# A change to a kernel

A Trainium2 kernel in raw Bass. Each change is traced through the code before it is run; then its result is given, and at the end why.

## The inputs

From the reference program:

~~~python
D_MODEL = 1024
BATCH = 1
SEQ = 256
DEPTH = 1
DEC_BATCH = 1
DEC_SEQ = 2048
PAST_LEN = 128
GRID_W = 64
EPS = 1e-6
N_HEADS = 8
N_KV_HEADS = 2
HEAD_DIM = 64
D_ATTN = N_HEADS * HEAD_DIM
D_KV = N_KV_HEADS * HEAD_DIM
Q_BLOCK = 128
ROPE_THETA = 10000.0
SSM_HEADS = 8
SSM_HEAD_DIM = 64
D_SSM = SSM_HEADS * SSM_HEAD_DIM
SSM_STATE = 64
SSM_GROUPS = 2
CONV_K = 5
CHUNK = 128
D_XBC = D_SSM + 2 * SSM_GROUPS * SSM_STATE
D_MIX = D_ATTN + D_SSM
D_IN_PROJ = D_ATTN + 2 * D_KV + D_SSM + D_XBC + 2 * SSM_HEADS
N_EGROUPS = 4
EXPERTS_PER_GROUP = 8
N_EXPERTS = N_EGROUPS * EXPERTS_PER_GROUP
TOP_K = 2
D_EXPERT = 512
MOE_BLOCK = 128
N_MOD = 6
kernel_name = "hymba_axial_gqa_bissd_hmoe_encoder"
~~~

The reference program's inputs, by name, type and shape:

~~~text
x_prompt: float32 [1, 256, 1024]
x_sample: float32 [1, 2048, 1024]
c_prompt: float32 [1, 1024]
c_sample: float32 [1, 1024]
w_ada: float32 [1, 1024, 6144]
b_ada: float32 [1, 6144]
norm1_g: float32 [1, 1024]
w_in: float32 [1, 1024, 2064]
q_norm_g: float32 [1, 64]
k_norm_g: float32 [1, 64]
attn_out_g: float32 [1, 512]
conv_w: float32 [1, 5, 1, 768]
conv_b: float32 [1, 768]
a_log: float32 [1, 2, 8]
dt_bias: float32 [1, 2, 8]
d_skip: float32 [1, 8]
ssm_norm_g: float32 [1, 512]
w_out: float32 [1, 1024, 1024]
norm2_g: float32 [1, 1024]
w_rg: float32 [1, 1024, 4]
b_rg: float32 [1, 4]
w_re: float32 [1, 4, 1024, 8]
b_re: float32 [1, 4, 8]
w1: float32 [1, 32, 1024, 512]
w3: float32 [1, 32, 1024, 512]
w2: float32 [1, 32, 512, 1024]
final_g: float32 [1024]
~~~

## The kernel

This version passes the check below. Parts that the changes do not touch are left out, as marked.

~~~python
# ... lines 1 to 3 stand in the diff
import concourse.bass as bass
from concourse import mybir
F32 = mybir.dt.float32
I32 = mybir.dt.int32
F32R = mybir.dt.float32r
ALU = mybir.AluOpType
ACT = mybir.ActivationFunctionType
AX = mybir.AxisListType
P = 128
D = 1024
KC = D // P
# ... lines 15 to 18 left out
ST = 256
NST = T // ST
HD = 64
NH, NKV = 8, 2
NQK = NH + NKV
GRID_W = 64
THETA = 10000.0
SSM_H, SSM_G, SSM_N = 8, 2, 64
D_SSM = 512
D_XBC = D_SSM + 2 * SSM_G * SSM_N
XC = D_XBC // P
TAPS = 5
# ... lines 31 to 36 stand in the diff
NE = NG * EG
# ... lines 38 to 44 stand in the diff
def wait_alone(eng, sem, value, passed):
    if isinstance(value, int):
        wait(eng, sem, value)
    else:
        eng.wait_ge(sem, value)
        eng.sem_inc(passed, 1)
class Tally:
    def __init__(self, eng, sem):
        self.eng, self.sem, self.base, self.n = eng, sem, 0, 0
    def done(self, instruction):
        instruction.then_inc(self.sem, 1)
        self.n += 1
    def link(self, instruction):
        self.done(instruction)
        self.eng.wait_ge(self.sem, self.base + self.n)
    def here(self):
        return self.base + self.n
    def at(self, base):
# ... lines 63 to 68 stand in the diff
        def sb(name, shape, dt=F32):
            return ctx.enter_context(nc.sbuf_tensor(name, shape, dt))
# ... lines 71 to 92 stand in the diff
            for src in ("c_prompt", "c_sample", "norm1_g", "norm2_g", "conv_w", "conv_b", "attn_out_g", "ssm_norm_g"):
                n = math.prod(I[src].shape) // P
                flat = I[src]
# ... lines 96 to 98 left out
                sp.dma_start(rows[at:at + n, :], flat.rearrange("(r p) -> r p", p=P)).then_inc(rows_in, 16)
# ... lines 100 to 114 stand in the diff
            gp.memset(S["empty_slots"][:, :, 0], 0).then_inc(zeroed, 1)
            gp.memset(S["empty_slots"][:, :, 1], 2 * T).then_inc(zeroed, 1)
            gp.wait_ge(zeroed, 3)
            gp.memset(S["kT1"][HD:HD + 1, :, :].bitcast(F32), 1.0).then_inc(zeroed, 1)
            gp.wait_ge(zeroed, 4)
            gp.dma_start(R["row_ids"].rearrange("(p b) o -> p b o", p=P), S["empty_slots"][:, :, :]).then_inc(zero_out, 16)
# ... lines 121 to 173 stand in the diff
        for u in range(2):
# ... lines 175 to 177 left out
def input_phase(nc, I, S, R):
    ctx = ExitStack()
    with ctx:
        def sb(name, shape, dt=F32):
# ... lines 182 to 191 stand in the diff
        qr = sb("qk_rotated", [P, 2, NQK * HD])
        hst = sb("head_stat", [P, 2, 3, NQK])
        rope = sb("rope_tables", [P, S_SAMPLE // P, 2, HD // 2])
        gain = sb("qk_gain", [P, NQK, HD])
# ... lines 196 to 201 left out
        ps_x = ctx.enter_context(nc.psum_tensor("ps_x", [P, KC, P], F32))
        ps_q = ctx.enter_context(nc.psum_tensor("ps_qT", [P, NH, P], F32))
# ... lines 204 to 213 stand in the diff
        q_turned, k_turned, q_staged, k_kept = sem("q_turned"), sem("k_turned"), sem("q_staged"), sem("k_kept")
        conv_ready, tail_ready = sem("conv_ready"), sem("tail_ready")
        act_own, dve_own = sem("act_own"), sem("dve_own")
        block = ctx.enter_context(nc.Block())
        conv_rows = R["conv"].rearrange("(c p) t -> p c t", p=P)
# ... lines 219 to 230 stand in the diff
                sp.dma_start(gain[:, h0:h0 + n, :], src).then_inc(consts_in, 16)
# ... lines 232 to 238 stand in the diff
                    sp.dma_start(R["z"][rows, :], zs[:, j, :]).then_inc(z_out[j], 16)
                    wait_alone(sp, q_staged, s * 2 + j + 1, S["passed"])
                    sp.dma_start(R["qT"][:, :, rows], qTs[:, :, :]).then_inc(q_out, 16)
# ... lines 242 to 257 left out
            gp.memset(tail[:, :, :], 0.0).then_inc(pool_zero, 1)
# ... lines 259 to 265 stand in the diff
                own.link(act.activation(xhat[:, j, :], x[:, j, :], ACT.Square, accum_out=stat[:, j, 0:1]))
                own.link(act.activation(stat[:, j, 1:2], stat[:, j, 0:1], ACT.Ln, scale=1.0 / D, bias=S["eps"][:, :]))
                own.link(act.activation(stat[:, j, 2:3], stat[:, j, 1:2], ACT.Exp, scale=-0.5))
                act.activation(xhat[:, j, :], x[:, j, :], ACT.Identity, scale=stat[:, j, 2:3]).then_inc(xhat_ready, 1)
# ... lines 270 to 280 left out
            def head_rms(s, j):
                act.wait_ge(var_ready, s * 2 + j + 1)
                own.link(act.activation(hst[:, j, 1, :], hst[:, j, 0, :], ACT.Ln, scale=1.0 / HD, bias=S["eps"][:, :]))
                act.activation(hst[:, j, 2, :], hst[:, j, 1, :], ACT.Exp, scale=-0.5).then_inc(rms_ready, 1)
            def take_z(s, j):
# ... lines 286 to 296 stand in the diff
                    head_rms(s, j)
                    take_z(s, j)
                    if not (isinstance(s, int) and s == NST - 1):
# ... lines 300 to 308 left out
        def _(pe):
            w = S["w_in"]
            def turn_x(s, j):
                pe.wait_ge(xhat_ready, s * 2 + j + 1)
                wait(pe, n1_ready, s * 2 + j)
                for k in range(KC):
                    last = nc.tensor.transpose(ps_x[:, k, :], xhat[:, j, k * P:(k + 1) * P], S["ident"][:, :])
                last.then_inc(x_turned, 1)
            def project(p, j, r, parts):
                at = 0
                for c0, n in parts:
                    for k in range(KC):
                        last = nc.tensor.matmul(ps_o[:, r, at:at + n], n1T[:, p, k, j * P:(j + 1) * P], w[:, k, c0:c0 + n],
                                                start=(k == 0), stop=(k == KC - 1))
                    at += n
                last.then_inc(proj[r], 1)
            def project_xbc(s, p, r):
                for c in range(2):
                    c0 = C_XBC + (2 * r + c) * P
# ... lines 328 to 331 left out
            def turn_qk(s, j):
                wait_alone(pe, qr_ready, s * 2 + j + 1, S["passed"])
                wait_alone(pe, q_staged, s * 2 + j, S["passed"])
                for h in range(NH):
                    last = nc.tensor.transpose(ps_q[0:HD, h, :], qr[:, j, h * HD:(h + 1) * HD], S["ident"][:, :])
                last.then_inc(q_turned, 1)
                wait_alone(pe, k_kept, s * 2 + j, S["passed"])
# ... lines 339 to 358 stand in the diff
                pe.wait_ge(k_taken, s * 2 + 2)
# ... lines 360 to 366 left out
        def _(dve):
            own = Tally(dve, dve_own)
            split = Tally(dve, kq_own)
            PROLOGUE, FIRST, STEP = 1, 17, 13
# ... lines 371 to 378 stand in the diff
# ... lines 379 to 391 left out
                parts = [rot[:, n, :].rearrange("p (h a d) -> p h a d", h=NQK, a=2) for n in range(4)]
# ... lines 393 to 398 left out
            def keep_qk(s, j):
# ... lines 400 to 404 left out
                cols = bass.ds(s * ST + j * P, P)
# ... lines 406 to 423 left out
# ... lines 424 to 431 stand in the diff
                split.at(s * 4)
# ... lines 433 to 451 left out
def query_tiles(eng, n):
    for t in range(2 if n > 2 else 0):
        yield t, t
    if n > 4:
        with eng.Fori(1, n // 2 - 1) as i:
            for u in range(2):
# ... lines 458 to 464 stand in the diff
    GQ = NH // NKV
    W = GQ * P
    PART = min(512, KT * P)
    H = KT * P // PART
# ... lines 469 to 475 stand in the diff
    AFTER_LAST = range(NS, NS + D_OUT)
    ctx = ExitStack()
    with ctx:
        def sb(name, shape, dt=F32):
            return ctx.enter_context(nc.sbuf_tensor(f"{name}_{g}", shape, dt))
        def sem(name):
            return ctx.enter_context(nc.semaphore(f"{name}_{g}"))
# ... lines 483 to 485 left out
# ... lines 486 to 492 stand in the diff
# ... lines 493 to 495 left out
        ps_m = ctx.enter_context(nc.psum_tensor(f"ps_max_{g}", [P, 2, 512], F32))
        ps_s = ctx.enter_context(nc.psum_tensor(f"ps_scores_{g}", [P, 2, 1024], F32))
# ... lines 498 to 500 left out
        scores, exp_done, pv_done, acc_done = (sem(n) for n in ("scores", "exp_done", "pv_done", "acc_done"))
# ... lines 502 to 518 left out
        def _(sp):
            def load(dst, t, hi, done):
                rows = slice(0, HD) if hi else slice(HD, P)
# ... lines 522 to 529 left out
# ... lines 530 to 535 stand in the diff
                    load_q(t + 1, 1 - p)
                if not (isinstance(t, int) and t >= NQ - 2):
# ... lines 538 to 543 left out
            sp.wait_ge(o_taken, NQ * NKV)
# ... lines 545 to 550 stand in the diff
            def maximum(t, p, n):
                h, part = divmod(n, H)
# ... lines 553 to 556 left out
                k0 = first * P + part * PART
# ... lines 558 to 562 left out
                    last = nc.tensor.matmul(ps_m[HD:HD + 1, h // 4, (h % 4) * P:(h % 4 + 1) * P], nm[:, p, h:h + 1], S["ident"][:, :],
                                            start=(h % 4 == 0), stop=(h % 4 == 3), skip_group_check=True)
# ... lines 565 to 604 left out
            for t, p in query_tiles(pe, NQ):
                for n in range(NS):
# ... lines 607 to 611 left out
                    if n == ROW_STEP and not is_last(t):
# ... lines 613 to 618 stand in the diff
                act.wait_ge(row_ready, t + 1)
                act.activation(ql[HD:HD + 1, p, :, :], ps_m[HD:HD + 1, :, :].rearrange("p b (h n) -> p (b h) n", n=P), ACT.Copy).then_inc(q_ready, 1)
# ... lines 621 to 643 left out
        def _(dve):
# ... lines 645 to 680 left out
            nc.vector.tensor_tensor(fold[:, :], S["ident"][:, 0:HD], S["ident"][:, HD:P], ALU.add).then_inc(fold_ready, 1)
            for n in range(NM):
                maximum(0, 0, n)
            for t, p in query_tiles(dve, NQ):
                for n in range(NS):
# ... lines 686 to 688 left out
# ... lines 689 to 694 stand in the diff
def ssm_phase(nc, I, S, R):
    ctx = ExitStack()
    H, N2, W = SSM_H, 2 * SSM_H, D_SSM
    GW = W // SSM_G
    HG = SSM_H // SSM_G
    ACS, EA, DT, DTDE, CD = range(5)
    with ctx:
        def sb(name, shape, dt=F32):
            return ctx.enter_context(nc.sbuf_tensor(name, shape, dt))
        def sem(name):
            return ctx.enter_context(nc.semaphore(name))
        xb = S["x_and_B"][:, :].rearrange("p (c t) -> p c t", c=XC - 1)
        cT, stats, stb, y, masks = S["cT"], S["stats"], S["back_states"], S["y"], S["masks"]
        bias = sb("dt_bias_row", [P, N2])
# ... lines 709 to 731 left out
        xs_ready, sacs_ready, sm_ready, turned, xt_ready, cbm_ready, cbd_ready = (sem(n) for n in ("xs_ready", "sacs_ready", "sm_ready", "turned", "xt_ready", "cbm_ready", "cbd_ready"))
# ... lines 733 to 762 left out
                nc.gpsimd.tensor_tensor(sacs[:, :, :], S["ident"][:, :].rearrange("p (o n) -> p o n", o=1).to_broadcast([P, N2, P]),
                                        stats[:, bass.ds(c, 1), ACS, :].rearrange("p o h -> p (o h)").rearrange("p (h o) -> p h o", o=1).to_broadcast([P, N2, P]),
                                        ALU.mult).then_inc(sacs_ready, 1)
# ... lines 766 to 851 left out
                    nc.tensor.transpose(b_x[:, n * P:(n + 1) * P], xs[:, p, n, :], S["ident"][:, :])
                wait(pe, cbm_ready, c)
                nc.tensor.transpose(b_c[:, 0:P], xs[:, p, 4, :], S["ident"][:, :])
# ... lines 855 to 944 left out
            def weights(c, p, d):
                dve.wait_ge(cbm_ready, c + 1)
                dve.wait_ge(e_ready, c * 2 + d + 1)
                v4 = e[:, p, d].rearrange("p (g k) n -> p g k n", g=SSM_G)
                m4 = cbm[:, p, d].rearrange("p g (o n) -> p g o n", o=1).to_broadcast([P, SSM_G, HG, P])
                nc.vector.tensor_tensor(v4, v4, m4, ALU.mult).then_inc(g_ready, 1)
# ... lines 951 to 991 left out
    ctx = ExitStack()
    H, W = SSM_H, D_SSM
    GW, HG = W // SSM_G, SSM_H // SSM_G
    EA, CD = 1, 4
    SLOTS, PARTS = 4, 3
    with ctx:
        def sb(name, shape, dt=F32):
            return ctx.enter_context(nc.sbuf_tensor(name, shape, dt))
        def sem(name):
            return ctx.enter_context(nc.semaphore(name))
# ... lines 1002 to 1092 left out
    ctx = ExitStack()
    with ctx:
        def sb(name, shape, dt=F32):
            return ctx.enter_context(nc.sbuf_tensor(name, shape, dt))
        def sem(name):
            return ctx.enter_context(nc.semaphore(name))
# ... lines 1099 to 1115 left out
        ps_m = ctx.enter_context(nc.psum_tensor("ps_mixT", [P, KC, P], F32))
# ... lines 1117 to 1120 left out
        m_in, x_in, h_out, n2_out = ([sem(f"{n}{j}") for j in range(2)] for n in ("m_in", "res_in", "h_out", "n2_out"))
# ... lines 1122 to 1124 left out
        act_own, dve_own = sem("act_own_o"), sem("dve_own_o")
# ... lines 1126 to 1192 left out
                    last = nc.tensor.transpose(ps_m[:, k, :], m[:, p, k * P:(k + 1) * P], S["ident"][:, :])
# ... lines 1194 to 1198 left out
                    last = nc.tensor.transpose(ps_n[:, k, :], n2[:, p, k * P:(k + 1) * P], S["ident"][:, :])
                last.then_inc(n_turned, 1)
            def project(t, p):
                pe.wait_ge(mT_ready, t + 1)
                wait(pe, o_taken, t)
                for n in range(2):
                    for k in range(KC):
                        last = nc.tensor.matmul(ps_o[:, n * 512:(n + 1) * 512], mT[:, p, k, :], w[:, k, n * 512:(n + 1) * 512],
                                                start=(k == 0), stop=(k == KC - 1))
                last.then_inc(o_ready, 1)
# ... lines 1209 to 1278 left out
def load_weights(sp, I, S, e, j, names, done):
    for name in names:
        src = I[name][0, bass.ds(e, 1), :, :].rearrange("o (k p) n -> p (o k) n", p=P)
        n = D if name == "w2" else DE
        dst = S["w2"][:, j, :] if name == "w2" else S["w13"][:, j, ("w1", "w3").index(name), :]
        sp.dma_start(dst.rearrange("p (k n) -> p k n", n=n), src).then_inc(done, 16)
def route_phase(nc, I, S, R):
# ... lines 1286 to 1291 stand in the diff
        def sem(name):
            return ctx.enter_context(nc.semaphore(name))
# ... lines 1294 to 1309 left out
# ... lines 1310 to 1315 stand in the diff
            sem(n) for n in ("route_in", "route_chain", "route_act", "route_both", "route_counted", "slots_ready", "ids_ready", "tables_ready"))
        scattered = S["pool_dma"]["scattered"]
# ... lines 1318 to 1320 left out
        def _(sp):
# ... lines 1322 to 1332 stand in the diff
                gp.iota(ids[:, k, :, 0], [[P, NT]], base=0, channel_multiplier=1).then_inc(ids_ready, 1)
# ... lines 1334 to 1348 left out
        def _(pe):
            pe.wait_ge(loaded, 48)
            pe.wait_ge(both, 3)
            for n in range(2):
                part = big[:, 3, n * HT:(n + 1) * HT, :].rearrange("p c e -> p (c e)")
# ... lines 1354 to 1359 stand in the diff
            V = nc.vector
# ... lines 1361 to 1393 left out
            L(V.tensor_tensor(S["weights"][:, 1, :], S["weights"][:, 0, :], g1[:, 6, :], ALU.mult))
# ... lines 1395 to 1452 left out
# ... lines 1453 to 1458 stand in the diff
    MB = MAX_BLOCKS
    PIECES, RING, PW = 12, 3, 2048
    UP_END, DOWN_END = (3, 7), (9, 11)
    with ctx:
        def sb(name, shape, dt=F32):
            return ctx.enter_context(nc.sbuf_tensor(name, shape, dt))
        def sem(name):
            return ctx.enter_context(nc.semaphore(name))
# ... lines 1467 to 1481 left out
        ps_x = ctx.enter_context(nc.psum_tensor("ps_blockT", [P, KC // 2, P], F32))
# ... lines 1483 to 1486 left out
        xg_in, y_out = ([S["pool_dma"][f"{n}{j}"] for j in range(2)] for n in ("xg_in", "y_out"))
        idx_ready, didx_ready, yb_free = sem("idx_ready"), sem("didx_ready"), sem("yb_free")
        hi_done, lo_done, used, up_split, down_split = (sem(n) for n in ("w_hi_done", "w_lo_done", "w_used", "up_split", "down_split"))
        turned, xh_done, xl_done, sg_ready, h_ready, h_turned, hh_done, hl_done, y_taken = (
            sem(n) for n in ("block_turned", "xh_done", "xl_done", "sg_ready", "eh_ready", "h_turned", "hh_done", "hl_done", "y_taken"))
# ... lines 1492 to 1521 left out
# ... lines 1522 to 1529 stand in the diff
                gp.indirect_dma_start(xg[:, j, :], None, R["n2"], bass.IndirectOffsetOnAxis(ap=idx[:, j, 0:1], axis=0)).then_inc(xg_in[j], 16)
            def scatter(b, j, turn):
                nc.gpsimd.tensor_copy(didx[:, j, :].rearrange("p (a o) -> p a o", a=1), table[:, bass.ds(b, 1), :]).then_inc(didx_ready, 1)
# ... lines 1533 to 1537 left out
# ... lines 1538 to 1553 stand in the diff
            def turn(b, j, r, i):
                pe.wait_ge(xg_in[j], i * 16 + 16)
                wait(pe, xl_done, b * 2 + r)
                for k in range(KC // 2):
                    c0 = (r * KC // 2 + k) * P
                    last = nc.tensor.transpose(ps_x[:, k, :], xg[:, j, c0:c0 + P], S["ident"][:, :])
# ... lines 1560 to 1583 left out
                    last = nc.tensor.transpose(ps_h[:, c, :], hb[:, j, c * P:(c + 1) * P], S["ident"][:, :])
# ... lines 1585 to 1744 left out
    ctx = ExitStack()
    with ctx:
        def sb(name, shape, dt=F32):
            return ctx.enter_context(nc.sbuf_tensor(name, shape, dt))
        def sem(name):
            return ctx.enter_context(nc.semaphore(name))
# ... lines 1751 to 1761 left out
        ws_ready, a_ready, summed, gated, res_ready, st_ready, inv_ready, o_ready, act_own = (
            sem(n) for n in ("ws_ready", "a_ready", "summed", "gated", "res_ready", "st_ready_c", "inv_ready_c", "o_ready_c", "act_own_c"))
# ... lines 1764 to 1815 left out
            def weights(t, p, turn):
                wait(dve, summed, t - 2)
                dve_w = S["weights"][:, :, bass.ds(t, 1)].rearrange("p k o -> p (k o)")
                nc.vector.tensor_scalar(ws[:, p, :], dve_w, 1.0, None, ALU.mult).then_inc(ws_ready, 1)
# ... lines 1820 to 1839 left out
def clear_released(nc):
    numbers = sorted(nc.released_uncleared_semaphores)
    with nc.Block() as block:
        @block.gpsimd
        def _(gp):
            first = previous = numbers[0]
            for n in numbers[1:] + [None]:
                if n != previous + 1:
                    gp.sem_clear(range(first, previous + 1))
                    first = n
                previous = n if n is not None else previous
def program(nc, I, O):
    R = {name: nc.dram_tensor(f"scratch_{name}", shape, dt).ap() for name, shape, dt in (
        ("mod", (2, 6 * D), F32), ("qT", (P, NH, T), F32), ("z", (T, 512), F32), ("conv", (D_XBC, CONV_W), F32),
        ("mix", (T, D), F32), ("h", (T, D), F32), ("n2", (T, D), F32),
        ("y", (2 * T, D), F32), ("row_ids", (P * TABLE_BLOCKS, 2), I32))}
    S = {}
    keep = ExitStack()
    with keep:
        def sb(name, shape, dt=F32, stack=keep):
            S[name] = stack.enter_context(nc.sbuf_tensor(name, shape, dt))
        S["passed"] = keep.enter_context(nc.semaphore("passed"))
        S["pool_dma"] = {n: keep.enter_context(nc.semaphore(n)) for n in (
            "zero_out", "scattered", "xg_in0", "xg_in1", "y_out0", "y_out1")}
# ... lines 1864 to 1871 stand in the diff
        with mixer:
# ... lines 1873 to 1885 stand in the diff
            S["w_out"] = S["x_and_B"][:, 0:KC * D].rearrange("p (k n) -> p k n", k=KC)
            S["w_out_loaded"] = out.enter_context(nc.semaphore("w_out_loaded"))
# ... lines 1888 to 1897 left out
        sb("weights", [P, 2, NT])
# ... lines 1899 to 1932 left out
    I = {name: nc.dram_tensor(f"in_{name}", a.shape, mybir.dt.from_np(a.dtype), kind="ExternalInput").ap()
         for name, a in arrays.items()}
# ... lines 1935 to 1939 left out
~~~

## The check

Each version is built for the chip and then run in the instruction-level simulator with its race detector on. The run must end, and the outputs must be finite and agree with the reference within bounds. A version can fail by a data race, a semaphore race, a deadlock, NaN or inf, wrong values, a read of memory that it has not written, or a refusal by the build. The simulator fills memory that was never written with NaN and refuses most reads of bytes that still belong to an earlier tile.

## Change 1, to the kernel above

~~~diff
--- before.py
+++ after.py
@@ -1,3 +1,4 @@
+import itertools
 import math
 from contextlib import ExitStack
 import numpy as np
@@ -31,6 +32,7 @@
 EPS = 1e-6
 C_Q, C_KV, C_Z, C_XBC, C_DT = 0, 512, 768, 1280, 2048
 D_PROJ = 2064
+W_IN_PARTS = ([(C_Q, 512)], [(C_KV, 256), (C_DT, 16)], [(C_Z, 512)], [(C_XBC, D_XBC)])
 CONV_BASE = (4, 268)
 CONV_W = CONV_BASE[1] + S_SAMPLE
 NG, EG = 4, 8
@@ -38,7 +40,9 @@
 DE = 512
 FC = DE // P
 MAX_BLOCKS = 2 * T // P + NE
-TABLE_BLOCKS = MAX_BLOCKS + 2
+MOD_FIRST, MOD_LAST, MOD_PART = 2 * D, 5 * D, 512
+MOD_SIDE = 3
+TABLE_BLOCKS = MAX_BLOCKS + 4
 def wait(eng, sem, value):
     if not (isinstance(value, int) and value <= 0):
         eng.wait_ge(sem, value)
@@ -63,6 +67,10 @@
         self.base, self.n = base, 0
 def rows_of(vector, n, length, offset=0):
     return bass.AP(tensor=vector.tensor, offset=offset, ap=[[0, n], [1, length]])
+def mod_cols(start, j):
+    return slice(start + j * MOD_PART, start + (j + 1) * MOD_PART)
+def side_rows(j):
+    return slice(j % MOD_SIDE * 32, j % MOD_SIDE * 32 + 2)
 def setup_phase(nc, I, S, R):
     ctx = ExitStack()
     with ctx:
@@ -71,22 +79,28 @@
         def sem(name):
             return ctx.enter_context(nc.semaphore(name))
         NV = 16 + 8 + 8 + TAPS * XC + XC + 4 + 4
+        HALF, SIDES = MOD_PART // 2, 2
         rows = sb("small_rows", [NV, P])
-        mrows = sb("mod_rows96", [96, P])
         sig = sb("c_sigmoid", [P, 16])
-        csilu = sb("c_silu", [P, 8, 2])
-        wada = sb("w_ada_tiles", [P, 3, KC, 512])
-        bada = sb("b_ada_rows", [2, 6 * D])
-        mrow = sb("mod_row", [2, 2, 512])
-        psum = ctx.enter_context(nc.psum_tensor("ps_setup", [P, 4, 512], F32))
+        csilu, x, xhat, stat, n1T = S["csilu"], S["x"], S["xhat"], S["norm_stat"], S["n1T"]
+        NJ = MOD_FIRST // MOD_PART
+        wada = sb("w_ada_tiles", [P, 3, KC, MOD_PART])
+        mod = sb("b_ada_and_mod", [P, NJ, HALF])
+        ps_c = ctx.enter_context(nc.psum_tensor("ps_cols", [P, 512], F32))
+        ps_m = ctx.enter_context(nc.psum_tensor("ps_mod", [P, 2, 512], F32))
+        ps_t = ctx.enter_context(nc.psum_tensor("ps_mod_cols", [P, 512], F32))
+        ps_x = ctx.enter_context(nc.psum_tensor("ps_x_first", [P, 2, KC, P], F32))
         rows_in, w_in_sem = sem("rows_in"), [sem(f"wada_in{n}") for n in range(3)]
+        bada_in = sem("b_ada_in")
         cols_ready, cols_done, silu_ready = sem("cols_ready"), sem("cols_done"), sem("silu_ready")
         sig_ready = sem("sig_ready")
-        mod_ready, mod_done, mod_out = sem("mod_ready"), sem("mod_done"), [sem("mod_out0"), sem("mod_out1")]
-        mrows_in, mcols_ready, act_done = sem("mrows_in"), sem("mcols_ready"), sem("act_done")
-        zeroed, zero_out, dve_s = sem("zeroed"), S["pool_dma"]["zero_out"], sem("dve_setup")
-        NJ = 6 * D // 512
+        mod_ready, mod_done, mod_turned = sem("mod_ready"), sem("mod_done"), sem("mod_turned")
+        act_own, affine_ready = sem("act_setup"), sem("norm_affine_ready")
+        zeroed, zero_out = sem("zeroed"), S["pool_dma"]["zero_out"]
         block = ctx.enter_context(nc.Block())
+        turned = [b[:, P:P + KC * 2].rearrange("p (j c g) -> p j c g", c=2, g=2) for b in (ps_c, ps_t)]
+        def side(h):
+            return slice(h * 32, h * 32 + 2)
         @block.sync
         def _(sp):
             at = 0
@@ -100,15 +114,24 @@
                 at += n
             assert at == NV
             sp.dma_start(S["ident"][:, :], I["const_ident"]).then_inc(rows_in, 16)
-            sp.dma_start(bada[:, :], rows_of(I["b_ada"], 2, 6 * D)).then_inc(rows_in, 16)
             wv = I["w_ada"].rearrange("l (k p) n -> p (l k) n", p=P)
-            for j in range(NJ):
+            def load_ada(j):
                 if j >= 3:
                     sp.wait_ge(mod_ready, j - 2)
-                sp.dma_start(wada[:, j % 3], wv[:, :, j * 512:(j + 1) * 512]).then_inc(w_in_sem[j % 3], 16)
-                if j == 2:
-                    wi = I["w_in"].rearrange("l (k p) n -> p (l k) n", p=P)
-                    sp.dma_start(S["w_in"][:, :, :], wi).then_inc(S["w_in_loaded"], 16)
+                sp.dma_start(wada[:, j % 3], wv[:, :, mod_cols(0, j)]).then_inc(w_in_sem[j % 3], 16)
+            load_ada(0)
+            for h in range(SIDES):
+                src = bass.AP(tensor=I["b_ada"].tensor, offset=h * HALF, ap=[[0, 2], [MOD_PART, NJ], [1, HALF]])
+                sp.dma_start(mod[side(h), :, :], src).then_inc(bada_in, 16)
+            for j in range(2):
+                sp.dma_start(x[:, j, :], I["x_prompt"][0, j * P:(j + 1) * P, :]).then_inc(S["x_in"][j], 16)
+            for j in range(1, NJ):
+                load_ada(j)
+            wi = I["w_in"].rearrange("l (k p) n -> p (l k) n", p=P)
+            for n, parts in enumerate(W_IN_PARTS):
+                for c0, width in parts:
+                    sp.dma_start(S["w_in"][:, :, c0:c0 + width], wi[:, :, c0:c0 + width]).then_inc(S["w_in_loaded"][n], 16)
+            sp.dma_start(S["w_ada_ahead"][:, :, :], wv[:, 0:KC // 2, mod_cols(MOD_FIRST, 0)]).then_inc(S["ada_ahead_in"], 16)
         @block.gpsimd
         def _(gp):
             gp.memset(S["eps"][:, :], EPS).then_inc(zeroed, 1)
@@ -121,53 +144,76 @@
             gp.wait_ge(zero_out, 16)
         @block.tensor
         def _(pe):
-            pe.wait_ge(rows_in, 16 * 10)
-            nc.tensor.transpose(psum[:, 0, 0:NV], rows[:, :], S["ident"][0:NV, 0:NV]).then_inc(cols_ready, 1)
+            def turn_x(j):
+                pe.wait_ge(S["xhat_ready"], j + 1)
+                for k in range(KC):
+                    last = nc.tensor.transpose(ps_x[:, j, k, :], xhat[:, j, k * P:(k + 1) * P], S["ident"][:, :])
+                last.then_inc(S["x_turned"], 1)
+            def modulate(j):
+                pe.wait_ge(w_in_sem[j % 3], 16 * (j // 3 + 1))
+                wait(pe, mod_done, SIDES * (j - 1))
+                for k in range(KC):
+                    for h in range(SIDES):
+                        last = nc.tensor.matmul(ps_m[side(h), j % 2, 0:HALF], csilu[:, k, :], wada[:, j % 3, k, h * HALF:(h + 1) * HALF],
+                                                start=(k == 0), stop=(k == KC - 1))
+                last.then_inc(mod_ready, 1)
+            def turn_mod(j):
+                pe.wait_ge(mod_done, SIDES * (j + 1))
+                for r in range(MOD_PART // P):
+                    h, c = divmod(r, HALF // P)
+                    last = nc.tensor.transpose(turned[h][:, j, c, :], mod[side(h), j, c * P:(c + 1) * P],
+                                               S["ident"][side(h), side(h)])
+                last.then_inc(mod_turned, 1)
+            pe.wait_ge(rows_in, 16 * 9)
+            nc.tensor.transpose(ps_c[:, 0:NV], rows[:, :], S["ident"][0:NV, 0:NV]).then_inc(cols_ready, 1)
             pe.wait_ge(silu_ready, 1)
             for j in range(NJ):
-                pe.wait_ge(w_in_sem[j % 3], 16 * (j // 3 + 1))
-                if j >= 2:
-                    pe.wait_ge(mod_done, j - 1)
-                for k in range(KC):
-                    last = nc.tensor.matmul(psum[0:2, 1 + j % 2, :], csilu[:, k, :], wada[:, j % 3, k, :],
-                                            start=(k == 0), stop=(k == KC - 1))
-                last.then_inc(mod_ready, 1)
-            pe.wait_ge(mrows_in, 16)
-            nc.tensor.transpose(psum[:, 3, 0:96], mrows[:, :], S["ident"][0:96, 0:96]).then_inc(mcols_ready, 1)
+                modulate(j)
+                if j > 0:
+                    turn_mod(j - 1)
+                if j >= NJ - 2:
+                    turn_x(j - (NJ - 2))
+            turn_mod(NJ - 1)
         @block.scalar
         def _(act):
+            own = Tally(act, act_own)
             act.wait_ge(cols_done, 1)
             act.activation(sig[:, :], S["cols"][:, 0:16], ACT.Sigmoid).then_inc(sig_ready, 1)
-            for j in range(NJ):
-                act.wait_ge(mod_done, j + 1)
-                act.dma_start(R["mod"][:, j * 512:(j + 1) * 512], mrow[:, j % 2, :]).then_inc(mod_out[j % 2], 16)
-            act.wait_ge(mod_out[0], 16 * (NJ // 2))
-            act.wait_ge(mod_out[1], 16 * (NJ // 2))
-            act.dma_start(mrows[:, :], R["mod"].rearrange("g (r p) -> (g r) p", p=P)).then_inc(mrows_in, 16)
+            act.wait_ge(zeroed, 1)
+            for j in range(2):
+                act.wait_ge(S["x_in"][j], 16)
+                own.link(act.activation(xhat[:, j, :], x[:, j, :], ACT.Square, accum_out=stat[:, j, 0:1]))
+                own.link(act.activation(stat[:, j, 1:2], stat[:, j, 0:1], ACT.Ln, scale=1.0 / D, bias=S["eps"][:, :]))
+                own.link(act.activation(stat[:, j, 2:3], stat[:, j, 1:2], ACT.Exp, scale=-0.5))
+                act.activation(xhat[:, j, :], x[:, j, :], ACT.Identity, scale=stat[:, j, 2:3]).then_inc(S["xhat_ready"], 1)
         @block.vector
         def _(dve):
-            own = Tally(dve, dve_s)
             dve.wait_ge(cols_ready, 1)
-            nc.vector.tensor_copy(S["cols"][:, :], psum[:, 0, 0:NV]).then_inc(cols_done, 1)
+            nc.vector.tensor_copy(S["cols"][:, :], ps_c[:, 0:NV]).then_inc(cols_done, 1)
             dve.wait_ge(cols_done, 1)
             dve.wait_ge(sig_ready, 1)
             nc.vector.tensor_tensor(csilu[:, :, :].rearrange("p k g -> p g k"),
                                     S["cols"][:, 0:16].rearrange("p (g k) -> p g k", g=2),
                                     sig[:, :].rearrange("p (g k) -> p g k", g=2), ALU.mult).then_inc(silu_ready, 1)
+            dve.wait_ge(bada_in, 16 * SIDES)
             for j in range(NJ):
                 dve.wait_ge(mod_ready, j + 1)
-                if j >= 2:
-                    dve.wait_ge(mod_out[j % 2], 16 * (j // 2))
-                nc.vector.tensor_tensor(mrow[:, j % 2, :], psum[0:2, 1 + j % 2, :],
-                                        bada[:, j * 512:(j + 1) * 512], ALU.add).then_inc(mod_done, 1)
-            dve.wait_ge(mcols_ready, 1)
-            mv = psum[:, 3, 0:96].rearrange("p (g m k) -> p g m k", g=2, m=6)
-            for n, (shift, scale, gain) in enumerate(((0, 1, 16), (3, 4, 24))):
-                for g in range(2):
-                    own.link(nc.vector.tensor_scalar(S["nscale"][:, n, g, :], mv[:, g, scale, :], 1.0, None, ALU.add))
-                    own.link(nc.vector.tensor_tensor(S["nscale"][:, n, g, :], S["nscale"][:, n, g, :],
-                                                     S["cols"][:, gain:gain + 8], ALU.mult))
-                    own.link(nc.vector.tensor_copy(S["nshift"][:, n, g, :], mv[:, g, shift, :]))
+                for h in range(SIDES):
+                    nc.vector.tensor_tensor(mod[side(h), j, :], ps_m[side(h), j % 2, 0:HALF], mod[side(h), j, :], ALU.add).then_inc(mod_done, 1)
+            dve.wait_ge(mod_turned, NJ)
+            columns = lambda a, h: a.rearrange("p (j h c) -> p h j c", j=2, h=SIDES)[:, h]
+            for h, g in itertools.product(range(SIDES), range(2)):
+                shift, scale = (turned[h][:, n * 2:n * 2 + 2, :, g] for n in range(2))
+                nc.vector.tensor_copy(columns(S["nshift"][:, g, :], h), shift).then_inc(affine_ready, 1)
+                nc.vector.scalar_tensor_tensor(columns(S["nscale"][:, g, :], h), scale, 1.0, columns(S["cols"][:, 16:24], h),
+                                               ALU.add, ALU.mult).then_inc(affine_ready, 1)
+            dve.wait_ge(affine_ready, 4 * SIDES)
+            for j in range(2):
+                dve.wait_ge(S["x_turned"], j + 1)
+                for k in range(KC):
+                    last = nc.vector.tensor_scalar(n1T[:, 0, k, j * P:(j + 1) * P], ps_x[:, j, k, :], S["nscale"][:, 0, k:k + 1],
+                                                   S["nshift"][:, 0, k:k + 1], ALU.mult, ALU.add)
+                last.then_inc(S["n1_ready"], 1)
 def steps(eng):
     yield 0, 0, 0
     with eng.Fori(0, (NST - 3) // 2) as i:
@@ -182,10 +228,7 @@
             return ctx.enter_context(nc.sbuf_tensor(name, shape, dt))
         def sem(name):
             return ctx.enter_context(nc.semaphore(name))
-        x = sb("x_tiles", [P, 2, D])
-        xhat = sb("xhat", [P, 2, D])
-        stat = sb("norm_stat", [P, 2, 3])
-        n1T = sb("n1T", [P, 2, KC, ST])
+        x, xhat, stat, n1T = S["x"], S["xhat"], S["norm_stat"], S["n1T"]
         qk = sb("qk_raw", [P, 2, NQK * HD])
         qn = sb("qk_norm", [P, 2, NQK * HD])
         rot = sb("rotary_parts", [P, 4, NQK * HD // 2])
@@ -204,10 +247,10 @@
         ps_k = ctx.enter_context(nc.psum_tensor("ps_kT", [P, 4, P], F32))
         ps_o = ctx.enter_context(nc.psum_tensor("ps_proj", [P, 3, 512], F32))
         consts_in, pool_zero = sem("consts_in"), sem("pool_zero")
-        x_in, z_out = ([sem(f"{n}{j}") for j in range(2)] for n in ("x_in", "z_out"))
+        x_in, z_out = S["x_in"], [sem(f"z_out{j}") for j in range(2)]
         q_out = sem("q_out")
         conv_stored, tail_stored, kq_own = sem("conv_stored"), sem("tail_stored"), sem("qk_split")
-        xhat_ready, x_turned, n1_ready = sem("xhat_ready"), sem("x_turned"), sem("n1_ready")
+        xhat_ready, x_turned, n1_ready = S["xhat_ready"], S["x_turned"], S["n1_ready"]
         proj = [sem(f"proj_ready{r}") for r in range(3)]
         q_taken, k_taken, z_staged, raw_ready = sem("q_taken"), sem("k_taken"), sem("z_staged"), sem("raw_ready")
         var_ready, rms_ready, qr_ready = sem("head_var_ready"), sem("head_rms_ready"), sem("qr_ready")
@@ -219,12 +262,10 @@
         SAMPLE_STEPS = range(1, NST)
         @block.sync
         def _(sp):
-            def load_x(s, g):
+            def load_x(s):
                 for j in range(2):
-                    src = I["x_sample"][0, bass.ds((s - 1) * ST + j * P, P), :] if g else I["x_prompt"][0, j * P:(j + 1) * P, :]
                     wait_alone(sp, xhat_ready, s * 2 - 1 + j, S["passed"])
-                    sp.dma_start(x[:, j, :], src).then_inc(x_in[j], 16)
-            load_x(0, 0)
+                    sp.dma_start(x[:, j, :], I["x_sample"][0, bass.ds((s - 1) * ST + j * P, P), :]).then_inc(x_in[j], 16)
             sp.dma_start(rope[:, :, :, :], I["const_rope"]).then_inc(consts_in, 16)
             for h0, n, name in ((0, NH, "q_norm_g"), (NH, NKV, "k_norm_g")):
                 src = bass.AP(tensor=I[name].tensor, offset=0, ap=[[0, P], [0, n], [1, HD]])
@@ -232,7 +273,7 @@
             for s, p, g in steps(sp):
                 last = isinstance(s, int) and s == NST - 1
                 if not last:
-                    load_x(s + 1, 1)
+                    load_x(s + 1)
                 for j in range(2):
                     rows = bass.ds(s * ST + j * P, P)
                     wait_alone(sp, z_staged, s * 2 + j + 1, S["passed"])
@@ -259,7 +300,7 @@
         @block.scalar
         def _(act):
             own = Tally(act, act_own)
-            PROLOGUE, STEP = 6, 8
+            STEP = 8
             def norm(s, j):
                 act.wait_ge(x_in[j], (s + 1) * 16)
                 wait(act, x_turned, s * 2 + j - 1)
@@ -286,11 +327,8 @@
                 act.wait_ge(proj[2], s * 3 + j + 1)
                 wait(act, z_out[j], s * 16)
                 act.activation(zs[:, j, :], ps_o[:, 2, :], ACT.Copy).then_inc(z_staged, 1)
-            norm(0, 0)
-            norm(0, 1)
-            assert own.n == PROLOGUE
             for s, p, g in steps(act):
-                own.at(PROLOGUE + s * STEP)
+                own.at(s * STEP)
                 for j in range(2):
                     take_q(s, j)
                     take_kv(s, j)
@@ -339,20 +377,24 @@
                 for h in range(NKV):
                     last = nc.tensor.transpose(ps_k[0:HD, h, :], qr[:, j, (NH + h) * HD:(NH + h + 1) * HD], S["ident"][:, :])
                 last.then_inc(k_turned, 1)
-            pe.wait_ge(S["w_in_loaded"], 16)
-            turn_x(0, 0)
-            turn_x(0, 1)
+            def weights(s, n):
+                if isinstance(s, int) and s == 0:
+                    pe.wait_ge(S["w_in_loaded"][n], 16 * len(W_IN_PARTS[n]))
             for s, p, g in steps(pe):
                 pe.wait_ge(n1_ready, s * 2 + 2)
                 for j in range(2):
                     wait(pe, q_taken, s * 2 + 1) if j else wait(pe, raw_ready, s * 3 - 2)
-                    project(p, j, 0, [(C_Q, 512)])
+                    weights(s, 0)
+                    project(p, j, 0, W_IN_PARTS[0])
                     if j == 1:
                         turn_qk(s, 0)
                     wait(pe, k_taken, s * 2 + 1) if j else wait(pe, raw_ready, s * 3 - 1)
-                    project(p, j, 1, [(C_KV, 256), (C_DT, 16)])
+                    weights(s, 1)
+                    project(p, j, 1, W_IN_PARTS[1])
                     wait(pe, z_staged, s * 2 + 1) if j else wait(pe, raw_ready, s * 3)
-                    project(p, j, 2, [(C_Z, 512)])
+                    weights(s, 2)
+                    project(p, j, 2, W_IN_PARTS[2])
+                weights(s, 3)
                 pe.wait_ge(q_taken, s * 2 + 2)
                 project_xbc(s, p, 0)
                 turn_qk(s, 1)
@@ -371,8 +413,8 @@
             def affine(s, p, g, j):
                 dve.wait_ge(x_turned, s * 2 + j + 1)
                 for k in range(KC):
-                    last = nc.vector.tensor_scalar(n1T[:, p, k, j * P:(j + 1) * P], ps_x[:, k, :], S["nscale"][:, 0, g, k:k + 1],
-                                                   S["nshift"][:, 0, g, k:k + 1], ALU.mult, ALU.add)
+                    last = nc.vector.tensor_scalar(n1T[:, p, k, j * P:(j + 1) * P], ps_x[:, k, :], S["nscale"][:, g, k:k + 1],
+                                                   S["nshift"][:, g, k:k + 1], ALU.mult, ALU.add)
                 last.then_inc(n1_ready, 1)
             def heads(s, g, j):
                 dve.wait_ge(q_taken, s * 2 + j + 1)
@@ -424,8 +466,6 @@
             own.link(nc.vector.tensor_scalar(gain[:, 0:NH, :], gain[:, 0:NH, :], HD ** -0.5, None, ALU.mult))
             dve.wait_ge(pool_zero, 1)
             nc.vector.sem_inc(conv_ready, 1)
-            affine(0, 0, 0, 0)
-            affine(0, 0, 0, 1)
             for s, p, g in steps(dve):
                 last = isinstance(s, int) and s == NST - 1
                 own.at(PROLOGUE + FIRST + (s - 1) * STEP if g else PROLOGUE)
@@ -458,7 +498,7 @@
                 yield i * 2 + u, u
     for t in (n - 2, n - 1):
         yield t, t % 2
-def attention_phase(nc, S, R, g):
+def attention_phase(nc, I, S, R, g):
     first = NT0 * g
     NQ = (NT - NT0) if g else NT0
     KT = NQ
@@ -469,7 +509,8 @@
     NM = NH * H
     HALF = KT // 2
     NS = NKV * HALF
-    SLOTS = 8
+    SLOTS = 8 if g else 4
+    NJ = 0 if g else (MOD_LAST - MOD_FIRST) // MOD_PART
     M_STEPS = max(1, NS - 2)
     ROW_STEP = NS - 2 if NS > 4 else NS - 1
     D_ADD, D_PV, D_OT, D_TURN, D_OUT = (1, 2, 3, 4, 5) if HALF > 5 else [1] * 5
@@ -486,7 +527,13 @@
         mx = sb("part_max", [P, 2, NH, H])
         nm = sb("neg_max", [P, 2, NH])
         pf = sb("probs", [P, SLOTS, 2 * W])
-        acc = sb("prob_sums", [P, 2 * W])
+        acc = sb("prob_sums", [P, 2 * W]) if HALF > 1 else None
+        if NJ:
+            wada = sb("w_ada_rest", [P, NJ * KC - KC // 2, MOD_PART])
+            bada = sb("b_ada_rest", [P, NJ // MOD_SIDE, MOD_PART])
+            mrow = sb("mod_row_rest", [P, NJ // MOD_SIDE, MOD_PART])
+            ada_in, bada_in = [sem(f"ada_rest_in{n}") for n in range(NJ // MOD_SIDE)], sem("b_ada_rest_in")
+            mod_ready, mod_done, mod_out = sem("mod_rest_ready"), sem("mod_rest_done"), sem("mod_rest_out")
         accf = sb("prob_sums_folded", [P, NKV, GQ, P])
         oT = sb("attn_T", [P, NKV, GQ, P])
         den = sb("denominators", [P, NKV, GQ])
@@ -530,6 +577,11 @@
             load_for_max(0, 0)
             load_q(0, 0)
             load_for_max(1, 1)
+            wv = I["w_ada"].rearrange("l (k p) n -> p (l k) n", p=P)
+            for j in range(NJ):
+                sp.dma_start(bada[side_rows(j), j // MOD_SIDE, :], rows_of(I["b_ada"], 2, MOD_PART, MOD_FIRST + j * MOD_PART)).then_inc(bada_in, 16)
+                k0 = 0 if j else KC // 2
+                sp.dma_start(wada[:, j * KC + k0 - KC // 2:(j + 1) * KC - KC // 2, :], wv[:, k0:, mod_cols(MOD_FIRST, j)]).then_inc(ada_in[j // MOD_SIDE], 16)
             for t, p in query_tiles(sp, NQ):
                 if not is_last(t):
                     wait_alone(sp, scores, t * NS, S["passed"])
@@ -545,6 +597,11 @@
             sp.dma_start(R["mix"][(NQ + first - 1) * P:(NQ + first) * P, 0:NH * HD], ob[:, 1, :, :].rearrange("p h d -> p (h d)")).then_inc(stored[1], 16)
             for p in range(2):
                 sp.wait_ge(stored[p], 16 * NQ // 2)
+            for j in range(NJ):
+                sp.wait_ge(mod_done, j + 1)
+                sp.dma_start(R["mod"][:, mod_cols(MOD_FIRST, j)], mrow[side_rows(j), j // MOD_SIDE, :]).then_inc(mod_out, 16)
+            if NJ:
+                sp.wait_ge(mod_out, 16 * NJ)
         @block.tensor
         def _(pe):
             kT1, kT2 = S["kT1"], S["kT2"]
@@ -613,6 +670,17 @@
                         row(t + 1, 1 - p)
             for step in AFTER_LAST:
                 follow(NQ - 1, 1, step)
+            for n in range(NJ // MOD_SIDE):
+                pe.wait_ge(ada_in[n], 16 * MOD_SIDE)
+                if n == 0:
+                    pe.wait_ge(S["ada_ahead_in"], 16)
+                    pe.wait_ge(exp_done, NQ * NS)
+                for k in range(KC):
+                    for j in range(n * MOD_SIDE, (n + 1) * MOD_SIDE):
+                        at = j * KC + k - KC // 2
+                        w = wada[:, at, :] if at >= 0 else S["w_ada_ahead"][:, k, :]
+                        last = nc.tensor.matmul(ps_s[side_rows(j), n, 0:MOD_PART], S["csilu"][:, k, :], w, start=(k == 0), stop=(k == KC - 1))
+                last.then_inc(mod_ready, 1)
         @block.scalar
         def _(act):
             def take_row(t, p):
@@ -689,6 +757,11 @@
                     follow(t, p, n)
             for step in AFTER_LAST:
                 follow(NQ - 1, 1, step)
+            for j in range(NJ):
+                dve.wait_ge(mod_ready, j // MOD_SIDE + 1)
+                dve.wait_ge(bada_in, 16 * NJ)
+                nc.vector.tensor_tensor(mrow[side_rows(j), j // MOD_SIDE, :], ps_s[side_rows(j), j // MOD_SIDE, 0:MOD_PART],
+                                        bada[side_rows(j), j // MOD_SIDE, :], ALU.add).then_inc(mod_done, 1)
         @block.gpsimd
         def _(gp):
             gp.memset(ones[:, :], 1.0).then_inc(ones_ready, 1)
@@ -1286,6 +1359,7 @@
     ctx = ExitStack()
     NR = NG + NE
     MB = TABLE_BLOCKS
+    NJ = (6 * D - MOD_LAST) // MOD_PART
     with ctx:
         def sb(name, shape, dt=F32):
             return ctx.enter_context(nc.sbuf_tensor(name, shape, dt))
@@ -1310,6 +1384,11 @@
         ebi = sb("block_expert_int", [P, MB], I32)
         bt = S["block_table"]
         ids = sb("assignment_ids", [P, 2, NT, 2], I32)
+        wada = sb("w_ada_last", [P, NJ, KC, MOD_PART])
+        bada = sb("b_ada_last", [P, MOD_PART])
+        mrow = sb("mod_row_last", [P, MOD_PART])
+        ps_g = ctx.enter_context(nc.psum_tensor("ps_mod_last", [P, MOD_PART], F32))
+        ada_in, mod_ready, mod_done, mod_out = (sem(n) for n in ("ada_last_in", "mod_last_ready", "mod_last_done", "mod_last_out"))
         ps_r = ctx.enter_context(nc.psum_tensor("ps_ranks", [P, 2, 512], F32))
         ps_t = ctx.enter_context(nc.psum_tensor("ps_totals", [P, 2, 512], F32))
         loaded, chain, act_s, both, counted, slots_ready, ids_ready, tables_ready = (
@@ -1322,11 +1401,19 @@
             sp.dma_start(rank_w[:, :], I["const_rank"]).then_inc(loaded, 16)
             sp.dma_start(ones[:, :], I["const_masks"][:, 2, :]).then_inc(loaded, 16)
             sp.dma_start(tables[:, :], rows_of(I["const_tables"], P, 12 + MB)).then_inc(loaded, 16)
+            for j in range(NJ):
+                cols = mod_cols(MOD_LAST, j)
+                sp.dma_start(bada[side_rows(j), :], rows_of(I["b_ada"], 2, MOD_PART, cols.start)).then_inc(ada_in, 16)
+                sp.dma_start(wada[:, j], I["w_ada"].rearrange("l (k p) n -> p (l k) n", p=P)[:, :, cols]).then_inc(ada_in, 16)
             sp.wait_ge(tables_ready, 1)
             for j in range(2):
                 e = sp.value_load(S["turn_expert"][0:1, j:j + 1], min_val=0, max_val=NE - 1)
                 load_weights(sp, I, S, e, j, ("w1", "w3"), S["up_in"][j])
                 load_weights(sp, I, S, e, j, ("w2",), S["down_in"][j])
+            for j in range(NJ):
+                sp.wait_ge(mod_done, j + 1)
+                sp.dma_start(R["mod"][:, mod_cols(MOD_LAST, j)], mrow[side_rows(j), :]).then_inc(mod_out, 16)
+            sp.wait_ge(mod_out, 16 * NJ)
         @block.gpsimd
         def _(gp):
             for k in range(2):
@@ -1354,6 +1441,11 @@
                 nc.tensor.matmul(ps_r[:, n, 0:HT * NE], rank_w[:, :], part, start=True, stop=True)
                 last = nc.tensor.matmul(ps_t[:, n, 0:HT * NE], ones[:, :], part, start=True, stop=True)
             last.then_inc(counted, 1)
+            pe.wait_ge(ada_in, 32 * NJ)
+            for k in range(KC):
+                for j in range(NJ):
+                    last = nc.tensor.matmul(ps_g[side_rows(j), :], S["csilu"][:, k, :], wada[:, j, k, :], start=(k == 0), stop=(k == KC - 1))
+            last.then_inc(mod_ready, 1)
         @block.vector
         def _(dve):
             own = Tally(dve, chain)
@@ -1453,6 +1545,10 @@
             L(V.tensor_tensor(turns[:, 1, :], turns[:, 1, :], turns[:, 2, :], ALU.add))
             L(V.tensor_copy(S["turn_expert"][:, :], turns[:, 0, :]))
             V.tensor_copy(S["first_block"][:, 0:NE], turns[:, 1, :]).then_inc(tables_ready, 1)
+            dve.wait_ge(mod_ready, 1)
+            dve.wait_ge(ada_in, 32 * NJ)
+            for j in range(NJ):
+                V.tensor_tensor(mrow[side_rows(j), :], ps_g[side_rows(j), :], bada[side_rows(j), :], ALU.add).then_inc(mod_done, 1)
             dve.wait_ge(tables_ready, 1)
 def expert_phase(nc, I, S, R):
     ctx = ExitStack()
@@ -1522,8 +1618,7 @@
         def _(gp):
             n = pairs(gp)
             def gather(b, j, turn):
-                if not isinstance(turn, int):
-                    wait_alone(gp, xg_in[j], turn * 16, S["passed"])
+                wait_alone(gp, xg_in[j], turn * 16, S["passed"])
                 nc.gpsimd.tensor_copy(idx[:, j, :].rearrange("p (a o) -> p a o", a=1), table[:, bass.ds(b, 1), :]).then_inc(idx_ready, 1)
                 wait_alone(gp, idx_ready, b + 1, S["passed"])
                 wait_alone(gp, turned, b * 2 - 2, S["passed"])
@@ -1538,16 +1633,17 @@
             gp.wait_ge(table_in, 16)
             gather(0, 0, 0)
             gather(1, 1, 0)
+            gather(2, 0, 1)
             with gp.Fori(0, n) as i:
-                for j in range(2):
-                    gather(i * 2 + 2 + j, j, i + 1)
+                gather(i * 2 + 3, 1, i + 1)
+                gather(i * 2 + 4, 0, i + 2)
                 for j in range(2):
                     scatter(i * 2 + j, j, i)
                 for j in range(2):
                     gp.wait_ge(y_out[j], i * 16 + 16)
                     gp.sem_inc(yb_free, 1)
             for j in range(2):
-                wait_alone(gp, xg_in[j], n * 16 + 16, S["passed"])
+                wait_alone(gp, xg_in[j], n * 16 + (32 - 16 * j), S["passed"])
         @block.tensor
         def _(pe):
             n = pairs(pe)
@@ -1864,8 +1960,9 @@
         sb("ident", [P, P])
         sb("eps", [P, 1])
         sb("cols", [P, 16 + 8 + 8 + TAPS * XC + XC + 4 + 4])
-        sb("nscale", [P, 2, 2, KC])
-        sb("nshift", [P, 2, 2, KC])
+        sb("csilu", [P, 8, 2])
+        sb("nscale", [P, 2, KC])
+        sb("nshift", [P, 2, KC])
         sb("dt_raw", [P, NT, 2 * SSM_H])
         sb("empty_slots", [P, TABLE_BLOCKS, 2], I32)
         mixer = ExitStack()
@@ -1873,13 +1970,22 @@
             sb("kT1", [HD + 1, NKV, T], F32R, stack=mixer)
             sb("kT2", [P, NKV, T], F32R, stack=mixer)
             sb("v", [P, NT, NKV * HD], stack=mixer)
+            sb("w_ada_ahead", [P, KC // 2, MOD_PART], stack=mixer)
+            S["ada_ahead_in"] = mixer.enter_context(nc.semaphore("ada_ahead_in"))
             with ExitStack() as first:
                 sb("w_in", [P, KC, D_PROJ], stack=first)
-                S["w_in_loaded"] = first.enter_context(nc.semaphore("w_in_loaded"))
+                S["w_in_loaded"] = [first.enter_context(nc.semaphore(f"w_in_loaded{n}")) for n in range(len(W_IN_PARTS))]
+                sb("x", [P, 2, D], stack=first)
+                sb("xhat", [P, 2, D], stack=first)
+                sb("norm_stat", [P, 2, 3], stack=first)
+                sb("n1T", [P, 2, KC, ST], stack=first)
+                S["x_in"] = [first.enter_context(nc.semaphore(f"x_in{j}")) for j in range(2)]
+                for name in ("xhat_ready", "x_turned", "n1_ready"):
+                    S[name] = first.enter_context(nc.semaphore(name))
                 setup_phase(nc, I, S, R)
                 input_phase(nc, I, S, R)
             for g in range(2):
-                attention_phase(nc, S, R, g)
+                attention_phase(nc, I, S, R, g)
         sb("logits", [P, NT, NG + NE])
         with ExitStack() as out:
             sb("x_and_B", [P, (XC - 1) * T], stack=out)
~~~

### Trace

1. The diff, hunk by hunk.
- Constants: `itertools`, `W_IN_PARTS`, `MOD_FIRST, MOD_LAST, MOD_PART` = 2048, 5120, 512, `MOD_SIDE` = 3, `TABLE_BLOCKS` = `MAX_BLOCKS` + 4, helpers `mod_cols`, `side_rows`.
- Setup buffers: `mod` [P,4,256]; PSUM `ps_c`, `ps_m`, `ps_t`, `ps_x`; views `turned`; NJ = 4.
- Setup sync: loads of `wada`, `mod` (`bada_in`), `x`, split `w_in`, `w_ada_ahead`.
- Setup tensor, scalar, vector: `modulate`, `turn_mod`, `turn_x`, step-0 norm and affine; `rows_in` 144.
- Input phase: `x`, `xhat`, `stat`, `n1T` and four semaphore names from `S`; prologues removed; per-part `weights` waits.
- Attention g = 0: `SLOTS` 4, `acc` optional, six modulation parts through `ps_s` to `R["mod"]`.
- Route phase: two parts through `ps_g`.
- Expert phase: gathers one block further ahead.
- `program`: new tensors and semaphores.

2. Setup counts. `rows_in`: eight row loads plus `ident` = 9 × 16, matching the wait. `wada` slot 0 is reloaded at j = 3 behind `mod_ready` ≥ 1; `modulate(3)` waits `w_in_sem[0]` ≥ 32. PSUM: 1 + 2 + 1 + 4 = 8 banks, exactly full.

3. `ps_m` reuse. `modulate(2)` writes bank 0 after `mod_done` ≥ 2 (both j = 0 adds), `modulate(3)` bank 1 after ≥ 4. `modulate(1)` writes the other bank. The two groups h = 0, 1 interleave with `start=(k == 0)` in one bank. Does the second start clear the first group's bits? The Trainium skill, "PSUM — Partial Sum Buffer", states the cleared region is the bank on the written quadrants only. Partitions 0:2 and 32:34 lie in different quadrants, so both sums hold.

4. `turn_mod`. Does its write into `ps_c` collide with the copy of `ps_c[:, 0:NV]`? That copy precedes `cols_done`, then `silu_ready`, which the tensor engine waits on first. Columns 128:144 against NV = 70: disjoint. h = 0 reads partitions 0:2 with `ident[0:2, 0:2]`, h = 1 partitions 32:34 with `ident[32:34, 32:34]`, an identity block. These row tiles go to different banks, `ps_c` and `ps_t`. `pe.wait_ge(mod_done, SIDES * (j + 1))` orders the read of `mod`; `dve.wait_ge(mod_turned, NJ)` orders the readback.

5. Values. `mod[side(h), j, c]` holds b_ada column j·512 + h·256 + c, the same column as the matmul's. `turned[h][:, j, c, g]` is chunk j·4 + h·2 + c; `columns` maps k = j·4 + h·2 + c. Shift is j = 0, 1 (columns 0:1024), scale j = 2, 3, gain `cols[:, 16:24]`, as in the old (0, 1, 16). The old n = 1 affine is dropped; a remaining reader of a four-index `nscale` is not among the printed lines. The adds take one PSUM input; `affine_ready` reaches 2·2·2 = 8 = `4 * SIDES`.

6. Moved norm. `act.wait_ge(zeroed, 1)` guards `eps`. `zeroed` is raised only by GpSimd memsets, `eps` first; the memset of `kT1` follows a wait for 3. Four `cols`-independent links order `stat` and `xhat`. `turn_x(0)` at j = 2, `turn_x(1)` at j = 3 wait `xhat_ready` 1, 2, and write separate bank pairs of `ps_x`. No wait cycle: the vector engine's affine comes after `mod_turned` = 4, which needs `mod_done` = 8 and, through the `turn_x` calls issued before `turn_mod(3)`, `xhat_ready` = 2; neither waits for the affine.

7. Input phase. Setup leaves `x_in[j]` = 16, `xhat_ready` = `x_turned` = `n1_ready` = 2, the values the removed prologues produced. `load_x(1)` waits `xhat_ready` ≥ 1, 2; `norm(1, j)` waits `x_in[j]` ≥ 32. With no prologue links `own.at(s * STEP)` starts at 0. The removed `turn_x(0, ·)` carried waits on `xhat_ready` and `n1_ready` only; the input-phase `ps_x` is first written by `turn_x(1, 0)` behind `n1_ready` ≥ 2. `W_IN_PARTS` covers 0:512, 512:768, 2048:2064, 768:1280, 1280:2048, all 2064 columns; part 1 waits 32 for two DMAs. Step 0 is a Python int, so the waits are emitted.

8. Attention g = 0: NQ = 2, HALF = 1, NS = 2, NJ = 6. `wada` has 44 rows: j = 0 loads rows 0:4 from `wv[:, 4:]`, j = 1 rows 4:12, j = 5 rows 36:44; `at` < 0 only for j = 0, k < 4, served by `w_ada_ahead` behind `ada_ahead_in`. `ada_in[n]` gets three DMAs, waited at 48; `bada_in` at 96. Is `ps_s` free? `pe.wait_ge(exp_done, NQ * NS)` = 4 closes it if the exponentials are its last readers; those lines are left out. `ps_s[·, n, 0:512]` is bank 2n: the adds for n = 0 read one bank while n = 1 matmuls write another. Quadrants 0, 32, 64 keep three groups apart. `pf` needs 4 slots for four steps; users of `acc` and `SLOTS` are left out. Space: `wada` 88 KiB, `w_ada_ahead` 8 KiB, less 16 KiB of `pf` and 4 KiB of `acc`; the total cannot be formed.

9. `R["mod"]`. Columns 0:2048 are no longer written; 2048:5120 are written in attention g = 0, closed by `mod_out` ≥ 96; 5120:6144 in the route phase, closed by `mod_out` ≥ 32. Does the output phase load more than 2048:5120 before the route phase? Its loads are left out.

10. Route phase. `ada_in`: four DMAs, 64 = `32 * NJ`. `ps_g` partitions 0:2 and 32:34, read after `mod_ready`. PSUM 1 + 2 + 2 among printed tensors. `MB` grows by 2 and sizes the load `12 + MB` from `const_tables`, whose construction is left out; reads stay in range only if it derives from `TABLE_BLOCKS`.

11. Expert gathers. Issue order is b = 0, 1, 2, then 3, 4 (i = 0), 5, 6 (i = 1), up to 2n + 2, so `idx_ready` ≥ b + 1 counts right. Slot 0 gets n + 2 gathers, slot 1 n + 1: final waits n·16 + 32 and n·16 + 16 agree. `gather(4, 0, 2)` waits `xg_in[0]` ≥ 32 before rewriting `idx`; `gather(2, 0, 1)` waits 16, which is why the int guard went. For turn 0 `wait` skips. Block 2n + 2 ≤ MAX_BLOCKS + 2 fits the table when 2n ≤ MAX_BLOCKS.

12. Deadlock? `gather(b)` waits `turned` ≥ 2b − 2: blocks 0..b − 2 turned, freeing slot j. `gather(2)` needs block 0 turned, needing `xg_in[0]` 16 and, for the second half, `xl_done` ≥ 1. At i = 0, `gather(4)` needs `turned` ≥ 6, block 2 turned, before `scatter(0)` and before the loop's own `yb_free` increments. The last trip needs `turned` ≥ 4n + 2, so block 2n must be turned, one past the computed pairs. `turn(b, j, r, i)` also waits `xl_done` ≥ 2b + r. The old code gathered blocks 2n and 2n + 1 but waited only `turned` ≥ 4n. Whether the tensor engine turns block 2n ahead, and block 2 without the loop's own `yb_free` increments, is decided in the left-out loop; the printed lines show the demand, not a shortfall.

13. Weighing. No printed line gives a certain fault. The open risks, in order of meeting: SBUF space in attention g = 0, unseen readers of `R["mod"]` and `acc`, and the `turned` ≥ 4n + 2 wait, which would hang if block 2n is never turned. The riskiest printed access is the matmul into `ps_s`, closed by `pe.wait_ge(exp_done, NQ * NS)`. The forecast is a pass, with a hang in the expert phase as the likeliest alternative.

Verdict before the run: it passes the check (chance of passing: 57 in 100).

### Result

The version passed the check. It also gave the right result on a Trainium2 chip.

## Why change 1 passed

A near version failed with a data race:

~~~text
PsumBankConflict: PSUM bank conflict (core 0): PE WRITE(ps_mod_cols) and the earlier PE WRITE(ps_mod_cols) both use PSUM bank 3, partitions 0-31, and nothing orders them: the earlier instruction is PE instruction #35 and engine PE is only synchronized with PE instructions through #17. PSUM collision: two Tensor Engine matmuls from different row tiles (stationary operands at SBUF partitions 0 and 32, tiling mode 32x128) write the same PSUM bank quadrant (partitions 0-127 and 0-127) without ordering. The PE array runs different row tiles of one tiling mode concurrently; on trn2 this is NRT error 1004 (PSUM_COLLISION) at 4 or more fp32 columns per matmul and silently wrong sums at 1-2 columns.
[cut]
~~~

From that version to this one (the hunks that bear on the fault; 2 others are left out):

~~~diff
--- before.py
+++ after.py
@@ -88,5 +89,5 @@
         ps_c = ctx.enter_context(nc.psum_tensor("ps_cols", [P, 512], F32))
         ps_m = ctx.enter_context(nc.psum_tensor("ps_mod", [P, 2, 512], F32))
-        ps_t = ctx.enter_context(nc.psum_tensor("ps_mod_cols", [P, 2 * KC, 2], F32))
+        ps_t = ctx.enter_context(nc.psum_tensor("ps_mod_cols", [P, 512], F32))
         ps_x = ctx.enter_context(nc.psum_tensor("ps_x_first", [P, 2, KC, P], F32))
         rows_in, w_in_sem = sem("rows_in"), [sem(f"wada_in{n}") for n in range(3)]
@@ -98,4 +99,5 @@
         zeroed, zero_out = sem("zeroed"), S["pool_dma"]["zero_out"]
         block = ctx.enter_context(nc.Block())
+        turned = [b[:, P:P + KC * 2].rearrange("p (j c g) -> p j c g", c=2, g=2) for b in (ps_c, ps_t)]
         def side(h):
             return slice(h * 32, h * 32 + 2)
@@ -160,5 +162,5 @@
                 for r in range(MOD_PART // P):
                     h, c = divmod(r, HALF // P)
-                    last = nc.tensor.transpose(ps_t[:, j * (MOD_PART // P) + r, :], mod[side(h), j, c * P:(c + 1) * P],
+                    last = nc.tensor.transpose(turned[h][:, j, c, :], mod[side(h), j, c * P:(c + 1) * P],
                                                S["ident"][side(h), side(h)])
                 last.then_inc(mod_turned, 1)
~~~

The tightest place is `turn_mod`. For each j it issues four transposes back to back, r = 0, 1 from `mod[side(0), ...]` (partitions 0:2) and r = 2, 3 from `mod[side(1), ...]` (partitions 32:34), with only `pe.wait_ge(mod_done, SIDES * (j + 1))` in front and no wait between them. These are two row tiles, and each writes all 128 PSUM partitions.

The rule comes from the Trainium skill, "PSUM — Partial Sum Buffer": different row tiles may not write the same bank at the same time, and software must keep them apart. The near version's message states it for row tiles of one tiling mode that write the same PSUM bank quadrant.

The near version wrote all four into `ps_t[:, j * (MOD_PART // P) + r, :]`, one tensor in one bank. Its message names `ps_mod_cols` twice, bank 3, stationary operands at partitions 0 and 32. The outputs are 2 fp32 columns wide, the case the message and the skill page give as silently wrong sums on trn2; that version on a chip: not run.

The line that keeps this version right is `turned = [... for b in (ps_c, ps_t)]`: h = 0 lands in `ps_c`, h = 1 in `ps_t`, separate banks. Reusing `ps_c` is safe because `pe.wait_ge(silu_ready, 1)` follows the copy of `ps_c[:, 0:NV]`, and the readback waits `mod_turned` ≥ NJ.

The trace in hindsight. Step 4 decided it: the two row tiles go to `ps_c` and `ps_t`. Its count "NV = 70" is false: XC = 768 / 128 = 6, so NV = 16 + 8 + 8 + 30 + 6 + 4 + 4 = 76; columns 128:144 are still disjoint from 0:76.

Step 6 is false in "Four `cols`-independent links order `stat` and `xhat`": there are three `own.link` calls per j, six in all; the fourth activation raises `S["xhat_ready"]`.

Steps 5, 8, 9, 10 and 12 rested on left-out lines. The pass settles them for this run: attention g = 0 fits, no unwritten part of `R["mod"]` is read, `acc` = None breaks nothing, the `const_tables` load stays in range, and the wait `turned` ≥ 4n + 2 is met.

To carry over. When a change issues back-to-back TensorE transposes or matmuls of one tiling mode whose stationary operands start at different 32-partition groups of SBUF, check that the row tiles write different PSUM banks or quadrants, or that a wait that covers the earlier one's completion or an explicit drain stands between them; disjoint columns of one bank quadrant are not enough.
